# A change to a kernel

A Trainium2 kernel in Tile for eight cores. Each change is traced through the code before it is run; then its result is given, and at the end why.

## The inputs

From the reference program:

~~~python
D_MODEL = 1024
BATCH = 1
SEQ = 1024
DEPTH = 1
N_META = 16
EPS = 1e-6
MLA_HEADS = 8
Q_LORA_RANK = 384
KV_LORA_RANK = 256
QK_NOPE_DIM = 128
QK_ROPE_DIM = 64
V_HEAD_DIM = 128
MLA_WIDTH = MLA_HEADS * V_HEAD_DIM
ROPE_THETA = 10000.0
Q_BLOCK = 128
HGRN_KEY_DIM = 128
HGRN_HEADS = D_MODEL // HGRN_KEY_DIM
HGRN_VAL_DIM = D_MODEL // HGRN_HEADS
HGRN_K_WIDTH = HGRN_HEADS * HGRN_KEY_DIM
HGRN_V_WIDTH = HGRN_HEADS * HGRN_VAL_DIM
CHUNK = 64
SUB_CHUNK = 16
N_SUB = CHUNK // SUB_CHUNK
HGRN_PAD = CHUNK - N_META
D_FF = -(-8 * D_MODEL // (3 * 256)) * 256
IN_SIZES = [Q_LORA_RANK, KV_LORA_RANK, QK_ROPE_DIM,
            HGRN_K_WIDTH, HGRN_K_WIDTH, HGRN_K_WIDTH, HGRN_V_WIDTH, HGRN_V_WIDTH,
            D_MODEL, D_MODEL]
IN_WIDTH = int(sum(IN_SIZES))
IN_SPLIT = [int(v) for v in np.cumsum(IN_SIZES)[:-1]]
kernel_name = "hybrid_mla_hgrn2_gated_encoder"
_drawn_inputs = setup_float32
def setup_float32(seed: int = 0) -> dict:
    key = jax.random.key(0)
    ks = jax.random.split(key, 20)
    f32 = jnp.float32
    nrm = lambda k, shape, fan_in: jax.random.normal(k, shape, f32) * fan_in ** -0.5
    gain = lambda k, shape: 1.0 + 0.02 * jax.random.normal(k, shape, f32)
    return {
        "x": jax.random.normal(ks[0], (BATCH, SEQ, D_MODEL), f32),
        "meta_tokens": jax.random.normal(ks[1], (N_META, D_MODEL), f32),
        "g_mix_pre": gain(ks[2], (DEPTH, D_MODEL)),
        "w_in": nrm(ks[3], (DEPTH, D_MODEL, IN_WIDTH), D_MODEL),
        "g_cq": gain(ks[4], (DEPTH, Q_LORA_RANK)),
        "g_ckv": gain(ks[5], (DEPTH, KV_LORA_RANK)),
        "w_uq": nrm(ks[6], (DEPTH, Q_LORA_RANK, MLA_HEADS * (QK_NOPE_DIM + QK_ROPE_DIM)), Q_LORA_RANK),
        "w_ukv": nrm(ks[7], (DEPTH, KV_LORA_RANK, MLA_HEADS * (QK_NOPE_DIM + V_HEAD_DIM)), KV_LORA_RANK),
        "lb_logits": 0.1 * jax.random.normal(ks[8], (DEPTH + 1, 2, HGRN_K_WIDTH), f32),
        "g_hgrn": gain(ks[9], (DEPTH, HGRN_VAL_DIM)),
        "w_o": nrm(ks[10], (DEPTH, D_MODEL, D_MODEL), D_MODEL),
        "g_mix_post": gain(ks[11], (DEPTH, D_MODEL)),
        "g_ffn_pre": gain(ks[12], (DEPTH, D_MODEL)),
        "w_gate": nrm(ks[13], (DEPTH, D_MODEL, D_FF), D_MODEL),
        "w_up": nrm(ks[14], (DEPTH, D_MODEL, D_FF), D_MODEL),
        "w_down": nrm(ks[15], (DEPTH, D_FF, D_MODEL), D_FF),
        "g_ffn_post": gain(ks[16], (DEPTH, D_MODEL)),
    }
def setup_float32(seed=0):
    import zlib
    import numpy as np
    out = dict(_drawn_inputs(seed))
    spreads = {}
    factors = {'meta_tokens': 2.798,
     'g_cq': 8.0,
     'g_ckv': 8.0,
     'lb_logits': 22.475,
     'g_hgrn': 25.128,
     'g_mix_post': 3.428,
     'g_ffn_pre': 3.474,
     'g_ffn_post': 17.473}
    for name, (base, spread) in spreads.items():
        noise = np.random.default_rng([zlib.crc32(name.encode()), seed]).standard_normal(out[name].shape)
        drawn = base * np.exp(spread * noise) if base else spread * noise
        out[name] = __import__('jax').numpy.asarray(drawn.astype(out[name].dtype))
    for name, factor in factors.items():
        out[name] = (out[name] * factor).astype(out[name].dtype)
    return out
def setup_inputs():
    return {k: jnp.asarray(v).astype(jnp.bfloat16) for k, v in setup_float32(0).items()}
~~~

## The kernel

This version passes the check below. Parts that the changes do not touch are left out, as marked.

~~~python
import numpy as np
import concourse.bass as bass
from concourse import mybir
from concourse.kernels.custom_comms.mesh import (
    tile_mesh_allgather_device,
    tile_mesh_alltoall_device,
)
BF = mybir.dt.bfloat16
F32 = mybir.dt.float32
U8 = mybir.dt.uint8
HF = mybir.dt.float16
AF = mybir.ActivationFunctionType
OP = mybir.AluOpType
AX = mybir.AxisListType
GROUPS = [list(range(8))]
L, T, M = 1040, 1024, 16
D = 1024
DFF = 2816
EPS = 1e-6
NJ = 8
SCALE = 192.0 ** -0.5
ALL = ("core_a", "core_b", "hbm")
def input_shard_spec():
    return {"w_uq": (None, None, ALL), "w_ukv": (None, None, ALL), "lb_logits": (None, None, ALL)}
def _tables():
    inv = 10000.0 ** (-np.arange(0, 64, 2, dtype=np.float32) / 64)
    ang = np.arange(L, dtype=np.float32)[:, None] * inv[None, :].astype(np.float32)
    cos, sin = np.cos(ang).T, np.sin(ang).T
    return np.concatenate([cos, cos, -sin, sin], axis=0).astype(np.float32)
def _bytes(shape, dt):
    n = int(np.prod(shape[1:])) * {BF: 2, HF: 2, F32: 4, U8: 1}[dt]
    return (n + 31) // 32 * 32
class Region:
    def __init__(self, pool, base, limit, name):
        self.pool, self.off, self.end, self.name = pool, base, base + limit, name
    def __call__(self, name, shape, dt):
        n = _bytes(shape, dt)
        assert self.off + n <= self.end, (self.name, name, self.off + n - self.end)
        t = self.pool.tile(list(shape), dt, name=name, tag=name, offset=self.off)
        self.off += n
        return t
def kernel(tc, ins, outs):
    nc = tc.nc
    V, S, G, PE, SY = nc.vector, nc.scalar, nc.gpsimd, nc.tensor, nc.sync
# ... lines 45 to 58 left out
    mf = np.tile((same & (sidx <= tidx)).astype(np.uint8), (1, 4))
    mb = np.tile((same & (sidx >= tidx)).astype(np.uint8), (1, 4))
    mask_d = nc.inline_tensor(np.concatenate([mf, mb], axis=1), name="mask_tab")
    with tc.sbuf_pool(name="ar", bufs=1) as pool, tc.psum_pool(name="ps", bufs=1) as psp:
        E0, E_N = 0, 63488
# ... lines 64 to 66 left out
        RE = Region(pool, E0, E_N, "E")
        RH = Region(pool, H0, H_N, "H")
        RR = Region(pool, R0, R_N, "R")
        RC = Region(pool, C0, 212800 - C0, "C")
        def big(name):
            return psp.tile([128, 1024], F32, name=name, tag="big", bufs=3)
        def sml(name, shape, dt):
            return psp.tile(list(shape), dt, name=name, tag="sml", bufs=2)
        xt2 = []
        for j in range(0, NJ, 2):
            t = RE("x%d" % j, [128, 2, 1024], BF)
            SY.dma_start(t[:], x[j * 128:(j + 2) * 128, :].rearrange("(b p) d -> p b d", p=128))
            xt2.append(t)
        ident = RC("ident", [128, 128], BF)
        S.dma_start(ident[:], ident_d[:, :])
        vecs = RC("vecs", [12, 128], BF)
        S.dma_start(vecs[0:8, :], ins["g_mix_pre"][0].rearrange("(k p) -> k p", p=128))
        S.dma_start(vecs[8:12, :], ins["lb_logits"].rearrange("l d w -> (l d) w"))
        meta_x = RE("meta_x", [16, 1024], BF)
        S.dma_start(meta_x[:], ins["meta_tokens"][:, :])
        hnT = RE("hnT", [128, 8, L], HF)
        wh = RE("wh", [128, 8, 7 * 128], BF)
        w7 = w_in[:, 704:704 + 7168].rearrange("(k p) (s c) -> p k s c", p=128, s=7)
        wc = RE("wc", [128, 8, 768], BF)
        def load_head(s):
            SY.dma_start(wh[:, :, s * 128:(s + 1) * 128], w7[:, :, s, bass.ds(pid * 128, 128)])
        for s in (1, 2, 0):
            load_head(s)
        SY.dma_start(wc[:, :, 0:704], w_in[:, 0:704].rearrange("(k p) c -> p k c", p=128))
        vec2 = RC("vec2", [13, 128], BF)
        SY.dma_start(vec2[0:3, :], ins["g_cq"][0].rearrange("(k p) -> k p", p=128))
        SY.dma_start(vec2[3:5, :], ins["g_ckv"][0].rearrange("(k p) -> k p", p=128))
        SY.dma_start(vec2[5:13, :], ins["g_ffn_pre"][0].rearrange("(k p) -> k p", p=128))
# ... lines 100 to 102 left out
        foldT = RC("fold", [128, 64], BF)
# ... lines 104 to 106 left out
        wuq = RR("wuq", [128, 3, 256], BF)
        SY.dma_start(wuq[:, :, 0:192], ins["w_uq"][0].rearrange("(k p) c -> p k c", p=128))
        wukv = RR("wukv", [128, 2, 256], BF)
        SY.dma_start(wukv[:], ins["w_ukv"][0].rearrange("(k p) c -> p k c", p=128))
        rq = RR("rq", [128, T], F32)
# ... lines 112 to 114 left out
        ghg = RC("ghg", [128, 128], BF)
        SY.dma_start(ghg[:], ins["g_hgrn"][0].partition_broadcast(128))
        wo = RC("wo", [128, 8, 1024], BF)
        SY.dma_start(wo[:], ins["w_o"][0].rearrange("(k p) c -> p k c", p=128))
        hown = RC("hown", [128, 1024], BF)
        SY.dma_start(hown[:], x[bass.ds(pid * 128, 128), :])
        gpost = RC("gpost", [128, 1024], BF)
        SY.dma_start(gpost[:], ins["g_mix_post"][0].partition_broadcast(128))
        gpost2 = RC("gpost2", [128, 1024], BF)
        SY.dma_start(gpost2[:], ins["g_ffn_post"][0].partition_broadcast(128))
        ones = RC("ones", [128, 128], BF)
        G.memset(ones[:], 1.0)
        rst = RH("rst", [128, T], BF)
        G.memset(rst[:], 1.0)
        G.memset(rst[:].rearrange("p (n c) -> p n c", c=128)[:, :, 0:1], 0.0)
        gT_ps = sml("gT_ps", [128, 12], BF)
        PE.transpose(gT_ps[:], vecs[:, :], ident[0:12, 0:12])
        gmix = RC("gmix", [128, 12], F32)
        V.tensor_copy(gmix[:], gT_ps[:])
        lbd = RC("lbd", [128, 4], F32)
        V.tensor_tensor(lbd[:, 0:2], gmix[:, 8:10], gmix[:, 10:12], OP.subtract)
        V.tensor_tensor(lbd[:, 2:4], gmix[:, 10:12], gmix[:, 8:10], OP.subtract)
        lb = RC("lb", [128, 4], F32)
        S.activation(lb[:], lbd[:], AF.Sigmoid)
        noml = RC("noml", [128, 2], F32)
        V.tensor_scalar(noml[:], lb[:, 2:4], -1.0, None, OP.mult)
        mhalf = RC("mhalf", [128, 8], F32)
        G.memset(mhalf[:], -0.5)
        def rstd(o, i, eps):
            p, n = o.shape[0], o.shape[1]
            G.tensor_scalar(o, i, eps, None, OP.add)
            G.tensor_tensor(o, o, mhalf[0:p, 0:n], OP.pow)
        junk = RH("junk", [128, 1024], BF)
        ssx = RC("ssx", [128, 9], F32)
        rsx = RC("rsx", [128, 9], F32)
        gmb = gmix[:, 0:8].unsqueeze(2)
        identh = RC("identh", [128, 128], HF)
        V.tensor_copy(identh[:], ident[:])
        dg_ = [RC("dg%d" % i, [128, 128], HF) for i in range(3)]
        def norm_T(src, np_, idx, col):
            S.activation(junk[0:np_, :], src, AF.Square, accum_out=ssx[0:np_, idx:idx + 1])
            rstd(rsx[0:np_, idx:idx + 1], ssx[0:np_, idx:idx + 1], D * EPS)
            dg = dg_[idx % 3]
            V.tensor_scalar(dg[0:np_, 0:np_], identh[0:np_, 0:np_], rsx[0:np_, idx:idx + 1], 32.0, OP.mult, OP.mult)
            tp = big("tp%d" % idx)[:].rearrange("p (k t) -> p k t", k=8)
            for k in range(8):
                PE.matmul(tp[:, k, 0:np_], src[:, k * 128:(k + 1) * 128], dg[0:np_, 0:np_], start=True, stop=True)
            V.tensor_tensor(hnT[:, 0:7, col:col + np_], tp[:, 0:7, 0:np_], gmb[:, 0:7, :].broadcast_to([128, 7, np_]), OP.mult)
            for k in range(7, 8):
                S.activation(hnT[:, k, col:col + np_], tp[:, k, 0:np_], AF.Copy, scale=gmix[:, k:k + 1])
        norm_T(meta_x[:], 16, 8, 0)
        for j in range(NJ):
            norm_T(xt2[j // 2][:, j % 2, :], 128, j, M + 128 * j)
        sg_off = [RH.off, RH.off + 4160]
        sg = [RH("sg0", [128, L], F32), RH("sg1", [128, T], F32)]
        b_ = [RH("b0", [128, T], F32), RH("b1", [128, T], F32)]
        bm = RH("bm", [128, 16], F32)
        et_ = [RH("et%d" % i, [128, T], BF) for i in range(3)]
        lat_off = RH.off
        def late(nm):
            o, shp = {"kq1": (0, [128, T]), "th": (2048, [128, 8, 384]), "g1": (8192, [128, 8, 128])}[nm]
            return pool.tile(shp, BF, name="l_" + nm, tag="l_" + nm, offset=lat_off + o)
        kk_ = [RR("k0", [128, L], BF), RR("k1", [128, T], BF)]
        qT = RR("qT", [128, T], BF)
        def projT(s, name):
            ps = big(name)
            for h in range(2):
                for k in range(8):
                    PE.matmul(ps[:, h * 512:(h + 1) * 512], wh[:, k, s * 128:(s + 1) * 128],
                              hnT[:, k, M + h * 512:M + (h + 1) * 512], start=(k == 0), stop=(k == 7))
            return ps
# ... lines 186 to 214 left out
        gffT = RC("gffT", [128, 8], F32)
# ... lines 216 to 232 left out
        rsc = RR("rsc", [128, 2, 144], F32)
        lnc = RR("lnc", [128, 2, 144], F32)
        epc = RC("epc", [128, 2], F32)
        G.memset(epc[:, 0:1], 384 * EPS)
        G.memset(epc[:, 1:2], 256 * EPS)
        for i in range(2):
            S.activation(lnc[:, i, :], ssc[:, i, :], AF.Ln, bias=epc[:, i:i + 1])
            S.activation(rsc[:, i, :], lnc[:, i, :], AF.Exp, scale=-0.5)
        mine = RR("mine", [128, 6, 128], HF)
        cm = RR("cm", [128, 5, 16], HF)
        krT = RC("krT", [65, L], HF)
        G.memset(krT[64:65, :], 64.0)
        for c in range(5):
            r = rsc[:, 0 if c < 3 else 1, :]
            V.scalar_tensor_tensor(mine[:, c, :], pcs[c][:, 0:128], gc[:, c:c + 1], r[:, 0:128], OP.mult, OP.mult)
            V.scalar_tensor_tensor(cm[:, c, :], pcs[c][:, 128:144], gc[:, c:c + 1], r[:, 128:144], OP.mult, OP.mult)
        rkp = RR("rkp", [128, 144], HF)
        V.tensor_tensor(rkp[:], pcs[5], rk[:], OP.mult)
        pkr = sml("pkr", [64, 144], F32)
        PE.matmul(pkr[:], foldT[:], rkp[:], start=True, stop=True)
        G.memset(mine[64:128, 5, :], 0.0)
        V.tensor_copy(mine[0:64, 5, :], pkr[:, 0:128])
        V.tensor_copy(krT[0:64, 0:16], pkr[:, 128:144])
        every = RR("every", [128, 8, 768], HF)
# ... lines 257 to 261 left out
        tga = RC("tga", [128, 8, 128], BF)
# ... lines 263 to 267 left out
        for j2 in range(4):
# ... lines 269 to 295 left out
        dt_ = [pool.tile([128, T], F32, name="dt%d" % i, tag="dt%d" % i, offset=sg_off[i]) for i in range(2)]
        cnt = [0, 0]
        def dtmp():
            cnt[0] += 1
            return dt_[cnt[0] % 2]
        def etmp():
            cnt[1] += 1
            return et_[cnt[1] % 3]
        def v4(t):
            return t[:].rearrange("p (n b c) -> p n b c", b=4, c=32)
        def v3(t):
            return t[:].rearrange("p (m c) -> p m c", c=32)
        Asb, kstT, qI, Sbf = [], [], [], []
# ... lines 309 to 312 left out
        def SH(nm, d):
            if nm not in shoff:
                shoff[nm] = RH.off
                RH.off += 2048
                assert RH.off <= RH.end
            return pool.tile([128, T], BF, name="%s%d" % (nm, d), tag="%s%d" % (nm, d), offset=shoff[nm])
        dec = []
        def hgrn_dir(d):
# ... lines 321 to 371 left out
            G.tensor_copy(Km[:, :, r3], Db[:, :, r2])
            def mulb(o, i, m):
                V.tensor_tensor(v4(o), v4(i), m[:, :, :].unsqueeze(3).broadcast_to([128, 8, 4, 32]), OP.mult)
            qi = qibuf[d]
# ... lines 376 to 384 left out
            A = Abuf[d]
            G.memset(A[:], 0.0)
            for half in range(2):
# ... lines 388 to 407 left out
                V.copy_predicated(A[:, hs, :], masks[:, d * 512:(d + 1) * 512].rearrange("p (n c) -> p n c", n=4), pd[:])
            Asb.append(A)
            kt = ktbuf[d]
            tp = sml("ktp%d" % d, [128, 8, 128], BF)
            for n in range(8):
                PE.transpose(tp[:, n, :], kst[:, n * 128:(n + 1) * 128], ident[:])
            S.copy(kt[:], tp[:])
            kstT.append(kt)
        hgrn_dir(0)
        qn = RR("qn", [128, T], HF)
        qr = RR("qr", [65, T], HF)
        rqp = RR("rqp", [128, T], HF)
        knT = RR("knT", [128, L], HF)
        pq1 = big("pq1")
        pq2 = big("pq2")
        for h in range(2):
            for k in range(3):
                mv = every[:, 4 * h:4 * h + 4, k * 128:(k + 1) * 128]
                PE.matmul(pq1[:, h * 512:(h + 1) * 512], wuq[:, k, 0:128], mv, start=(k == 0), stop=(k == 2))
        for h in range(2):
            for k in range(3):
                mv = every[:, 4 * h:4 * h + 4, k * 128:(k + 1) * 128]
                PE.matmul(pq2[:, h * 512:(h + 1) * 512], wuq[:, k, 128:256], mv, start=(k == 0), stop=(k == 2))
        S.copy(qn[:], pq1[:])
        V.tensor_tensor(rqp[:], pq2[:], rq[:], OP.mult)
        pqr = big("pqr")
        for h in range(2):
            PE.matmul(pqr[0:64, h * 512:(h + 1) * 512], foldT[:], rqp[:, h * 512:(h + 1) * 512], start=True, stop=True)
        S.copy(qr[0:64, :], pqr[0:64, :])
        pk = big("pk")
        for h in range(2):
            for k in range(2):
                mv = every[:, 4 * h:4 * h + 4, 384 + k * 128:384 + (k + 1) * 128]
                PE.matmul(pk[:, h * 512:(h + 1) * 512], wukv[:, k, 0:128], mv, start=(k == 0), stop=(k == 1))
        pkm = sml("pkm", [128, 16], F32)
        for k in range(2):
            PE.matmul(pkm[:], wukv[:, k, 0:128], cm[:, 3 + k, :], start=(k == 0), stop=(k == 1))
        S.copy(knT[:, M:L], pk[:])
        V.tensor_copy(knT[:, 0:M], pkm[:])
        G.tensor_copy(krT[0:64, M:L].rearrange("p (r t) -> p r t", r=8), every[0:64, :, 640:768])
        vv = RC("vv", [128, 9, 129], BF)
        G.memset(vv[:, :, 128:129], 1.0)
        pv = big("pv")
        for n in range(8):
            for k in range(2):
                PE.matmul(pv[:, n * 128:(n + 1) * 128], every[:, n, 384 + k * 128:384 + (k + 1) * 128], wukv[:, k, 128:256],
                          start=(k == 0), stop=(k == 1))
        S.copy(vv[:, 0:8, 0:128], pv[:].rearrange("p (n c) -> p n c", n=8))
        pv2 = sml("pv2", [16, 128], F32)
        for k in range(2):
            PE.matmul(pv2[:], cm[:, 3 + k, :], wukv[:, k, 128:256], start=(k == 0), stop=(k == 1))
        V.tensor_copy(vv[0:16, 8, 0:128], pv2[:])
        mx = RC("mx", [128, 8], F32)
        mxm = RC("mxm", [128, 8], F32)
        nz = RC("nz", [128, 8, 65], BF)
        G.memset(nz[:], 0.0)
        psm = sml("psm", [128, 8, 16], F32)
        for j in range(8):
            c = slice(j * 128, (j + 1) * 128)
            ps = big("s1_%d" % j)
            for h in range(2):
                kc = slice(M + h * 512, M + (h + 1) * 512)
                PE.matmul(ps[:, h * 512:(h + 1) * 512], qn[:, c], knT[:, kc], start=True, stop=False)
                PE.matmul(ps[:, h * 512:(h + 1) * 512], qr[0:64, c], krT[0:64, kc], start=False, stop=True)
            V.tensor_reduce(mx[:, j:j + 1], ps[:], AX.X, OP.max)
            PE.matmul(psm[:, j, :], qn[:, c], knT[:, 0:M], start=True, stop=False)
            PE.matmul(psm[:, j, :], qr[0:64, c], krT[0:64, 0:M], start=False, stop=True)
        V.tensor_reduce(mxm[:], psm[:], AX.X, OP.max)
        V.tensor_tensor(mx[:], mx[:], mxm[:], OP.max)
        V.tensor_scalar(nz[:, :, 64], mx[:], -1.0 / 64, None, OP.mult)
        pmr = big("pmr")
        for j in range(8):
            PE.matmul(pmr[0:65, j * 128:(j + 1) * 128], nz[:, j, :], ident[:], start=True, stop=True)
        S.copy(qr[64:65, :], pmr[64:65, :])
        P = pool.tile([128, 9, T], BF, name="P", tag="P", offset=E0 + 45056)
        for n in range(9):
            kc = slice(M + n * 128, M + (n + 1) * 128) if n < 8 else slice(0, M)
            kp = 128 if n < 8 else M
            ps = big("s2_%d" % n)
            for h in range(2):
                c = slice(h * 512, (h + 1) * 512)
                PE.matmul(ps[0:kp, c], knT[:, kc], qn[:, c], start=True, stop=False)
                PE.matmul(ps[0:kp, c], krT[:, kc], qr[:, c], start=False, stop=True)
            S.activation(P[0:kp, n, :], ps[0:kp, :], AF.Exp, scale=SCALE)
        hgrn_dir(1)
        for d in range(2):
            St = RC("St%d" % d, [128, 128], F32)
            Sb = RC("Sb%d" % d, [128, 8, 128], BF)
            pu = big("pu%d" % d)
            for n in range(8):
                PE.matmul(pu[:, n * 128:(n + 1) * 128], kstT[d][:, n, :], vT[:, n, :], start=True, stop=True)
            if d == 0:
                tpm = sml("tpm", [16, 128], BF)
                PE.transpose(tpm[:], ksm[:], ident[:])
                kmT = RH("kmT", [16, 128], BF)
# ... lines 503 to 522 left out
        for n in range(8):
# ... lines 524 to 527 left out
            if n < 7:
                PE.matmul(o, qI[1][:, c], Sbf[1][:, n, :], start=False, stop=False)
            PE.matmul(o, qI[0][:, c], Sbf[0][:, n, :], start=False, stop=True)
        osq = RC("osq", [128, T], BF)
        S.activation(osq[:], po_[:], AF.Square)
        V.tensor_reduce(sso[:], osq[:].rearrange("p (n c) -> p n c", n=8), AX.X, OP.add)
        rstd(rso[:], sso[:], 128 * EPS)
        for n in range(8):
            V.scalar_tensor_tensor(rr[:, n, :], po_[:, n * 128:(n + 1) * 128], rso[:, n:n + 1], Gt[:, n, :], OP.mult, OP.mult)
        ma_off = RC.off
        RC.off += 768
        mixT = RC("mixT", [128, 8, 128], BF)
        rsm = RC("rsm", [128, 8], F32)
        tps = None
        ptm = sml("ptm", [128, 8, 128], BF)
        for j in range(8):
            c = slice(j * 128, (j + 1) * 128)
            po = sml("po_a%d" % j, [128, 129], F32) if False else big("po_a%d" % j)[:, 0:129]
            for n in range(9):
                kp = 128 if n < 8 else M
                PE.matmul(po[:], P[0:kp, n, c], vv[0:kp, n, :], start=(n == 0), stop=(n == 8))
            V.reciprocal(rsm[:, j:j + 1], po[:, 128:129])
            ma = pool.tile([128, 128], BF, name="ma%d" % j, tag="ma%d" % j, offset=ma_off + 256 * (j % 3))
            V.scalar_tensor_tensor(ma[:], po[:, 0:128], rsm[:, j:j + 1], tga[:, j, :], OP.mult, OP.mult)
            V.tensor_tensor(ma[:], ma[:], rr[:, j, :], OP.add)
            PE.transpose(ptm[:, j, :], ma[:], ident[:])
        S.copy(mixT[:], ptm[:])
        mixR = RC("mixR", [128, 8, 128], BF)
        tile_mesh_alltoall_device(tc, mixR[:], mixT[:], replica_groups=GROUPS)
        wg = pool.tile([128, 8, DFF], BF, name="wg", tag="wg", offset=E0)
        wu = pool.tile([128, 8, DFF], BF, name="wu", tag="wu", offset=H0)
        wd = pool.tile([128, 22, 1024], BF, name="wd", tag="wd", offset=R0)
# ... lines 560 to 563 left out
        for k in range(0, 8, 2):
            SY.dma_start(wg[:, k:k + 2, :], wgs[:, k:k + 2, :])
        for k in range(0, 8, 2):
            SY.dma_start(wu[:, k:k + 2, :], wus[:, k:k + 2, :])
        for k in range(0, 22, 4):
            e = min(22, k + 4)
            SY.dma_start(wd[:, k:e, :], wds[:, k:e, :])
        H2 = Region(pool, E0 + 45056, E_N - 45056, "H2")
        def j2(i):
            return pool.tile([128, 1024], BF, name="j2_%d" % i, tag="j2_%d" % i, offset=h2t_end)
        h2t_end = H2.off + 4096 + 2048 + 2048
        py = big("py")
        for h in range(2):
            for k in range(8):
                PE.matmul(py[:, h * 512:(h + 1) * 512], mixR[:, k, :], wo[:, k, h * 512:(h + 1) * 512], start=(k == 0), stop=(k == 7))
        st = RC("st", [128, 6], F32)
        S.activation(j2(0)[:], py[:], AF.Square, accum_out=st[:, 0:1])
        rstd(st[:, 1:2], st[:, 0:1], D * EPS)
        V.tensor_scalar(st[:, 1:2], st[:, 1:2], 32.0, None, OP.mult)
        h2 = H2("h2", [128, 1024], F32)
        V.scalar_tensor_tensor(h2[:], py[:], st[:, 1:2], gpost[:], OP.mult, OP.mult)
        V.tensor_tensor(h2[:], h2[:], hown[:], OP.add)
        h2b = H2("h2b", [128, 1024], BF)
        V.tensor_copy(h2b[:], h2[:])
        S.activation(j2(1)[:], h2[:], AF.Square, accum_out=st[:, 2:3])
        rstd(st[:, 3:4], st[:, 2:3], D * EPS)
        V.tensor_scalar(st[:, 3:4], st[:, 3:4], 32.0, None, OP.mult)
        pt = sml("pt", [128, 8, 128], BF)
        for k in range(8):
            PE.transpose(pt[:, k, :], h2b[:, k * 128:(k + 1) * 128], ident[:])
        h2T = H2("h2T", [128, 8, 128], BF)
        V.tensor_tensor(h2T[:], pt[:], gffT[:, :].unsqueeze(2).broadcast_to([128, 8, 128]), OP.mult)
        acc = big("acc")
        ffT = H2("ffT", [128, 22, 128], BF)
        for i, (f0, fn) in enumerate(fch):
            pgu = big("pgu%d" % i)
            for k in range(8):
                PE.matmul(pgu[:, 0:fn], h2T[:, k, :], wg[:, k, f0:f0 + fn], start=(k == 0), stop=(k == 7))
            for k in range(8):
                PE.matmul(pgu[:, 512:512 + fn], h2T[:, k, :], wu[:, k, f0:f0 + fn], start=(k == 0), stop=(k == 7))
            sl = pool.tile([128, 512], BF, name="sil%d" % i, tag="sil%d" % i, offset=H2.off + 2048 * (i % 2))
            S.activation(sl[:, 0:fn], pgu[:, 0:fn], AF.Silu, scale=st[:, 3:4])
            ff = pool.tile([128, 512], BF, name="ff%d" % i, tag="ff%d" % i, offset=H2.off + 2048 * (i % 2) + 1024)
            V.scalar_tensor_tensor(ff[:, 0:fn], pgu[:, 512:512 + fn], st[:, 3:4], sl[:, 0:fn], OP.mult, OP.mult)
            nt = fn // 128
            ptf = sml("ptf%d" % i, [128, 4, 128], BF)
            for u in range(nt):
                PE.transpose(ptf[:, u, :], ff[:, u * 128:(u + 1) * 128], ident[:])
            V.tensor_copy(ffT[:, 4 * i:4 * i + nt, :], ptf[:, 0:nt, :])
            for u in range(nt):
                f = 4 * i + u
                for h in range(2):
                    PE.matmul(acc[:, h * 512:(h + 1) * 512], ffT[:, f, :], wd[:, f, h * 512:(h + 1) * 512],
                              start=(f == 0), stop=(f == 21))
        S.activation(j2(2)[:], acc[:], AF.Square, accum_out=st[:, 4:5])
        rstd(st[:, 5:6], st[:, 4:5], D * EPS)
        V.tensor_scalar(st[:, 5:6], st[:, 5:6], 32.0, None, OP.mult)
        of = pool.tile([128, 1024], F32, name="of", tag="of", offset=E0 + 2048)
        V.scalar_tensor_tensor(of[:], acc[:], st[:, 5:6], gpost2[:], OP.mult, OP.mult)
        ob = pool.tile([128, 1024], BF, name="ob", tag="ob", offset=E0)
        V.tensor_tensor(ob[:], of[:], h2[:], OP.add)
        print("SBUF left", {r.name: r.end - r.off for r in (RE, RH, RR, RC, H2)})
        oall = pool.tile([128, 8, 1024], BF, name="oall", tag="oall", offset=H0)
        tile_mesh_allgather_device(tc, oall[:], ob[:], "R p f -> S p R f", replica_groups=GROUPS)
        SY.dma_start(out[0].rearrange("(r p) f -> p r f", p=128), oall[:])
~~~

## The check

Each version is built for the chip and then run in the instruction-level simulator with its race detector on. The run must end, and the outputs must be finite and agree with the reference within bounds. A version can fail by a data race, a semaphore race, a deadlock, NaN or inf, wrong values, a read of memory that it has not written, or a refusal by the build. The simulator fills memory that was never written with NaN and refuses most reads of bytes that still belong to an earlier tile. Tile gives a tile its slot at its first write; tiles of one tag take their slots in the order in which the code first writes them, while other ready work may be reordered; a deadlock over slots is found when the kernel is built.

## Change 1, to the kernel above

~~~diff
--- before.py
+++ after.py
@@ -72,18 +72,24 @@
             return psp.tile([128, 1024], F32, name=name, tag="big", bufs=3)
         def sml(name, shape, dt):
             return psp.tile(list(shape), dt, name=name, tag="sml", bufs=2)
-        xt2 = []
-        for j in range(0, NJ, 2):
-            t = RE("x%d" % j, [128, 2, 1024], BF)
-            SY.dma_start(t[:], x[j * 128:(j + 2) * 128, :].rearrange("(b p) d -> p b d", p=128))
-            xt2.append(t)
+        xt = [None] * NJ
+        def load_x(eng, j, n):
+            t = RE("x%d" % j, [128, n, 1024], BF)
+            eng.dma_start(t[:], x[j * 128:(j + n) * 128, :].rearrange("(b p) d -> p b d", p=128))
+            for i in range(n):
+                xt[j + i] = t[:, i, :]
         ident = RC("ident", [128, 128], BF)
+        vecs = RC("vecs", [12, 128], BF)
+        meta_x = RE("meta_x", [16, 1024], BF)
+        load_x(SY, 0, 1)
         S.dma_start(ident[:], ident_d[:, :])
-        vecs = RC("vecs", [12, 128], BF)
         S.dma_start(vecs[0:8, :], ins["g_mix_pre"][0].rearrange("(k p) -> k p", p=128))
+        load_x(SY, 1, 1)
+        load_x(SY, 2, 2)
         S.dma_start(vecs[8:12, :], ins["lb_logits"].rearrange("l d w -> (l d) w"))
-        meta_x = RE("meta_x", [16, 1024], BF)
         S.dma_start(meta_x[:], ins["meta_tokens"][:, :])
+        load_x(SY, 4, 2)
+        load_x(SY, 6, 2)
         hnT = RE("hnT", [128, 8, L], HF)
         wh = RE("wh", [128, 8, 7 * 128], BF)
         w7 = w_in[:, 704:704 + 7168].rearrange("(k p) (s c) -> p k s c", p=128, s=7)
@@ -122,6 +128,8 @@
         SY.dma_start(gpost[:], ins["g_mix_post"][0].partition_broadcast(128))
         gpost2 = RC("gpost2", [128, 1024], BF)
         SY.dma_start(gpost2[:], ins["g_ffn_post"][0].partition_broadcast(128))
+        G.tensor_scalar(gpost[:], gpost[:], 32.0, None, OP.mult)
+        G.tensor_scalar(gpost2[:], gpost2[:], 32.0, None, OP.mult)
         ones = RC("ones", [128, 128], BF)
         G.memset(ones[:], 1.0)
         rst = RH("rst", [128, T], BF)
@@ -131,19 +139,11 @@
         PE.transpose(gT_ps[:], vecs[:, :], ident[0:12, 0:12])
         gmix = RC("gmix", [128, 12], F32)
         V.tensor_copy(gmix[:], gT_ps[:])
-        lbd = RC("lbd", [128, 4], F32)
-        V.tensor_tensor(lbd[:, 0:2], gmix[:, 8:10], gmix[:, 10:12], OP.subtract)
-        V.tensor_tensor(lbd[:, 2:4], gmix[:, 10:12], gmix[:, 8:10], OP.subtract)
-        lb = RC("lb", [128, 4], F32)
-        S.activation(lb[:], lbd[:], AF.Sigmoid)
-        noml = RC("noml", [128, 2], F32)
-        V.tensor_scalar(noml[:], lb[:, 2:4], -1.0, None, OP.mult)
         mhalf = RC("mhalf", [128, 8], F32)
         G.memset(mhalf[:], -0.5)
         def rstd(o, i, eps):
             p, n = o.shape[0], o.shape[1]
-            G.tensor_scalar(o, i, eps, None, OP.add)
-            G.tensor_tensor(o, o, mhalf[0:p, 0:n], OP.pow)
+            G.scalar_tensor_tensor(o, i, eps, mhalf[0:p, 0:n], OP.add, OP.pow)
         junk = RH("junk", [128, 1024], BF)
         ssx = RC("ssx", [128, 9], F32)
         rsx = RC("rsx", [128, 9], F32)
@@ -162,9 +162,17 @@
             V.tensor_tensor(hnT[:, 0:7, col:col + np_], tp[:, 0:7, 0:np_], gmb[:, 0:7, :].broadcast_to([128, 7, np_]), OP.mult)
             for k in range(7, 8):
                 S.activation(hnT[:, k, col:col + np_], tp[:, k, 0:np_], AF.Copy, scale=gmix[:, k:k + 1])
-        norm_T(meta_x[:], 16, 8, 0)
         for j in range(NJ):
-            norm_T(xt2[j // 2][:, j % 2, :], 128, j, M + 128 * j)
+            norm_T(xt[j], 128, j, M + 128 * j)
+            if j == 3:
+                norm_T(meta_x[:], 16, 8, 0)
+        lbd = RC("lbd", [128, 4], F32)
+        V.tensor_tensor(lbd[:, 0:2], gmix[:, 8:10], gmix[:, 10:12], OP.subtract)
+        V.tensor_tensor(lbd[:, 2:4], gmix[:, 10:12], gmix[:, 8:10], OP.subtract)
+        lb = RC("lb", [128, 4], F32)
+        S.activation(lb[:], lbd[:], AF.Sigmoid)
+        noml = RC("noml", [128, 2], F32)
+        V.tensor_scalar(noml[:], lb[:, 2:4], -1.0, None, OP.mult)
         sg_off = [RH.off, RH.off + 4160]
         sg = [RH("sg0", [128, L], F32), RH("sg1", [128, T], F32)]
         b_ = [RH("b0", [128, T], F32), RH("b1", [128, T], F32)]
@@ -240,8 +248,7 @@
             S.activation(rsc[:, i, :], lnc[:, i, :], AF.Exp, scale=-0.5)
         mine = RR("mine", [128, 6, 128], HF)
         cm = RR("cm", [128, 5, 16], HF)
-        krT = RC("krT", [65, L], HF)
-        G.memset(krT[64:65, :], 64.0)
+        krT = RC("krT", [64, L], HF)
         for c in range(5):
             r = rsc[:, 0 if c < 3 else 1, :]
             V.scalar_tensor_tensor(mine[:, c, :], pcs[c][:, 0:128], gc[:, c:c + 1], r[:, 0:128], OP.mult, OP.mult)
@@ -414,81 +421,6 @@
             S.copy(kt[:], tp[:])
             kstT.append(kt)
         hgrn_dir(0)
-        qn = RR("qn", [128, T], HF)
-        qr = RR("qr", [65, T], HF)
-        rqp = RR("rqp", [128, T], HF)
-        knT = RR("knT", [128, L], HF)
-        pq1 = big("pq1")
-        pq2 = big("pq2")
-        for h in range(2):
-            for k in range(3):
-                mv = every[:, 4 * h:4 * h + 4, k * 128:(k + 1) * 128]
-                PE.matmul(pq1[:, h * 512:(h + 1) * 512], wuq[:, k, 0:128], mv, start=(k == 0), stop=(k == 2))
-        for h in range(2):
-            for k in range(3):
-                mv = every[:, 4 * h:4 * h + 4, k * 128:(k + 1) * 128]
-                PE.matmul(pq2[:, h * 512:(h + 1) * 512], wuq[:, k, 128:256], mv, start=(k == 0), stop=(k == 2))
-        S.copy(qn[:], pq1[:])
-        V.tensor_tensor(rqp[:], pq2[:], rq[:], OP.mult)
-        pqr = big("pqr")
-        for h in range(2):
-            PE.matmul(pqr[0:64, h * 512:(h + 1) * 512], foldT[:], rqp[:, h * 512:(h + 1) * 512], start=True, stop=True)
-        S.copy(qr[0:64, :], pqr[0:64, :])
-        pk = big("pk")
-        for h in range(2):
-            for k in range(2):
-                mv = every[:, 4 * h:4 * h + 4, 384 + k * 128:384 + (k + 1) * 128]
-                PE.matmul(pk[:, h * 512:(h + 1) * 512], wukv[:, k, 0:128], mv, start=(k == 0), stop=(k == 1))
-        pkm = sml("pkm", [128, 16], F32)
-        for k in range(2):
-            PE.matmul(pkm[:], wukv[:, k, 0:128], cm[:, 3 + k, :], start=(k == 0), stop=(k == 1))
-        S.copy(knT[:, M:L], pk[:])
-        V.tensor_copy(knT[:, 0:M], pkm[:])
-        G.tensor_copy(krT[0:64, M:L].rearrange("p (r t) -> p r t", r=8), every[0:64, :, 640:768])
-        vv = RC("vv", [128, 9, 129], BF)
-        G.memset(vv[:, :, 128:129], 1.0)
-        pv = big("pv")
-        for n in range(8):
-            for k in range(2):
-                PE.matmul(pv[:, n * 128:(n + 1) * 128], every[:, n, 384 + k * 128:384 + (k + 1) * 128], wukv[:, k, 128:256],
-                          start=(k == 0), stop=(k == 1))
-        S.copy(vv[:, 0:8, 0:128], pv[:].rearrange("p (n c) -> p n c", n=8))
-        pv2 = sml("pv2", [16, 128], F32)
-        for k in range(2):
-            PE.matmul(pv2[:], cm[:, 3 + k, :], wukv[:, k, 128:256], start=(k == 0), stop=(k == 1))
-        V.tensor_copy(vv[0:16, 8, 0:128], pv2[:])
-        mx = RC("mx", [128, 8], F32)
-        mxm = RC("mxm", [128, 8], F32)
-        nz = RC("nz", [128, 8, 65], BF)
-        G.memset(nz[:], 0.0)
-        psm = sml("psm", [128, 8, 16], F32)
-        for j in range(8):
-            c = slice(j * 128, (j + 1) * 128)
-            ps = big("s1_%d" % j)
-            for h in range(2):
-                kc = slice(M + h * 512, M + (h + 1) * 512)
-                PE.matmul(ps[:, h * 512:(h + 1) * 512], qn[:, c], knT[:, kc], start=True, stop=False)
-                PE.matmul(ps[:, h * 512:(h + 1) * 512], qr[0:64, c], krT[0:64, kc], start=False, stop=True)
-            V.tensor_reduce(mx[:, j:j + 1], ps[:], AX.X, OP.max)
-            PE.matmul(psm[:, j, :], qn[:, c], knT[:, 0:M], start=True, stop=False)
-            PE.matmul(psm[:, j, :], qr[0:64, c], krT[0:64, 0:M], start=False, stop=True)
-        V.tensor_reduce(mxm[:], psm[:], AX.X, OP.max)
-        V.tensor_tensor(mx[:], mx[:], mxm[:], OP.max)
-        V.tensor_scalar(nz[:, :, 64], mx[:], -1.0 / 64, None, OP.mult)
-        pmr = big("pmr")
-        for j in range(8):
-            PE.matmul(pmr[0:65, j * 128:(j + 1) * 128], nz[:, j, :], ident[:], start=True, stop=True)
-        S.copy(qr[64:65, :], pmr[64:65, :])
-        P = pool.tile([128, 9, T], BF, name="P", tag="P", offset=E0 + 45056)
-        for n in range(9):
-            kc = slice(M + n * 128, M + (n + 1) * 128) if n < 8 else slice(0, M)
-            kp = 128 if n < 8 else M
-            ps = big("s2_%d" % n)
-            for h in range(2):
-                c = slice(h * 512, (h + 1) * 512)
-                PE.matmul(ps[0:kp, c], knT[:, kc], qn[:, c], start=True, stop=False)
-                PE.matmul(ps[0:kp, c], krT[:, kc], qr[:, c], start=False, stop=True)
-            S.activation(P[0:kp, n, :], ps[0:kp, :], AF.Exp, scale=SCALE)
         hgrn_dir(1)
         for d in range(2):
             St = RC("St%d" % d, [128, 128], F32)
@@ -534,21 +466,95 @@
         rstd(rso[:], sso[:], 128 * EPS)
         for n in range(8):
             V.scalar_tensor_tensor(rr[:, n, :], po_[:, n * 128:(n + 1) * 128], rso[:, n:n + 1], Gt[:, n, :], OP.mult, OP.mult)
-        ma_off = RC.off
-        RC.off += 768
+        qn = RR("qn", [128, T], HF)
+        qr = RR("qr", [64, T], HF)
+        rqp = RR("rqp", [128, T], HF)
+        knT = RR("knT", [128, L], HF)
+        pq1 = big("pq1")
+        pq2 = big("pq2")
+        for h in range(2):
+            for k in range(3):
+                mv = every[:, 4 * h:4 * h + 4, k * 128:(k + 1) * 128]
+                PE.matmul(pq1[:, h * 512:(h + 1) * 512], wuq[:, k, 0:128], mv, start=(k == 0), stop=(k == 2))
+        for h in range(2):
+            for k in range(3):
+                mv = every[:, 4 * h:4 * h + 4, k * 128:(k + 1) * 128]
+                PE.matmul(pq2[:, h * 512:(h + 1) * 512], wuq[:, k, 128:256], mv, start=(k == 0), stop=(k == 2))
+        S.copy(qn[:], pq1[:])
+        V.tensor_tensor(rqp[:], pq2[:], rq[:], OP.mult)
+        pqr = big("pqr")
+        for h in range(2):
+            PE.matmul(pqr[0:64, h * 512:(h + 1) * 512], foldT[:], rqp[:, h * 512:(h + 1) * 512], start=True, stop=True)
+        S.copy(qr[:, :], pqr[0:64, :])
+        pk = big("pk")
+        for h in range(2):
+            for k in range(2):
+                mv = every[:, 4 * h:4 * h + 4, 384 + k * 128:384 + (k + 1) * 128]
+                PE.matmul(pk[:, h * 512:(h + 1) * 512], wukv[:, k, 0:128], mv, start=(k == 0), stop=(k == 1))
+        pkm = sml("pkm", [128, 16], F32)
+        for k in range(2):
+            PE.matmul(pkm[:], wukv[:, k, 0:128], cm[:, 3 + k, :], start=(k == 0), stop=(k == 1))
+        S.copy(knT[:, M:L], pk[:])
+        V.tensor_copy(knT[:, 0:M], pkm[:])
+        G.tensor_copy(krT[0:64, M:L].rearrange("p (r t) -> p r t", r=8), every[0:64, :, 640:768])
+        vv = RC("vv", [128, 9, 128], BF)
+        pv = big("pv")
+        for n in range(8):
+            for k in range(2):
+                PE.matmul(pv[:, n * 128:(n + 1) * 128], every[:, n, 384 + k * 128:384 + (k + 1) * 128], wukv[:, k, 128:256],
+                          start=(k == 0), stop=(k == 1))
+        S.copy(vv[:, 0:8, 0:128], pv[:].rearrange("p (n c) -> p n c", n=8))
+        pv2 = sml("pv2", [16, 128], F32)
+        for k in range(2):
+            PE.matmul(pv2[:], cm[:, 3 + k, :], wukv[:, k, 128:256], start=(k == 0), stop=(k == 1))
+        V.tensor_copy(vv[0:16, 8, 0:128], pv2[:])
+        psm = sml("psm", [128, 8, 16], F32)
+        for j in range(8):
+            c = slice(j * 128, (j + 1) * 128)
+            PE.matmul(psm[:, j, :], qn[:, c], knT[:, 0:M], start=True, stop=False)
+            PE.matmul(psm[:, j, :], qr[:, c], krT[:, 0:M], start=False, stop=True)
+        sm_ = RC("sm_", [128, 8, 16], F32)
+        V.tensor_copy(sm_[:], psm[:])
+        mxm = RC("mxm", [128, 8], F32)
+        V.tensor_reduce(mxm[:], sm_[:], AX.X, OP.max)
+        mx = RC("mx", [128, 8], F32)
+        nb = RC("nb", [128, 8], F32)
+        zs = RC("zs", [128, 8, 2], F32)
+        rsm = RC("rsm", [128, 8], F32)
+        AT = Region(pool, E0 + 45056, E_N - 45056, "AT")
+        Pb = [AT.off + 2112 * i for i in range(3)]
+        Tb = [AT.off + 3 * 2112 + 2304 * i for i in range(3)]
+        mab = [AT.off + 3 * (2112 + 2304) + 256 * i for i in range(3)]
         mixT = RC("mixT", [128, 8, 128], BF)
-        rsm = RC("rsm", [128, 8], F32)
-        tps = None
         ptm = sml("ptm", [128, 8, 128], BF)
         for j in range(8):
             c = slice(j * 128, (j + 1) * 128)
-            po = sml("po_a%d" % j, [128, 129], F32) if False else big("po_a%d" % j)[:, 0:129]
+            ps = big("s_%d" % j)
+            for h in range(2):
+                kc = slice(M + h * 512, M + (h + 1) * 512)
+                PE.matmul(ps[:, h * 512:(h + 1) * 512], qn[:, c], knT[:, kc], start=True, stop=False)
+                PE.matmul(ps[:, h * 512:(h + 1) * 512], qr[:, c], krT[:, kc], start=False, stop=True)
+            V.tensor_reduce(mx[:, j:j + 1], ps[:], AX.X, OP.max)
+            V.tensor_scalar(nb[:, j:j + 1], mx[:, j:j + 1], mxm[:, j:j + 1], -SCALE, OP.max, OP.mult)
+            P = pool.tile([128, L], BF, name="P%d" % j, tag="P%d" % j, offset=Pb[j % 3])
+            S.activation(P[:, 0:T], ps[:], AF.Exp, scale=SCALE, bias=nb[:, j:j + 1], accum_out=zs[:, j, 0:1])
+            S.activation(P[:, T:L], sm_[:, j, :], AF.Exp, scale=SCALE, bias=nb[:, j:j + 1], accum_out=zs[:, j, 1:2])
+            tq = psp.tile([128, 2, 8, 128], BF, name="tq%d" % j, tag="big", bufs=3)
+            for n in range(8):
+                PE.transpose(tq[:, 0, n, :], P[:, n * 128:(n + 1) * 128], ident[:])
+            PE.transpose(tq[0:M, 1, 4, :], P[:, T:L], ident[:])
+            PT = pool.tile([128, 9, 128], BF, name="PT%d" % j, tag="PT%d" % j, offset=Tb[j % 3])
+            S.copy(PT[:, 0:4, :], tq[:, 0, 0:4, :])
+            V.tensor_copy(PT[:, 4:8, :], tq[:, 0, 4:8, :])
+            V.tensor_copy(PT[0:M, 8, :], tq[0:M, 1, 4, :])
+            po = tq[:, 1, 0:2, :].rearrange("p a b -> p (a b)").bitcast(F32)
             for n in range(9):
                 kp = 128 if n < 8 else M
-                PE.matmul(po[:], P[0:kp, n, c], vv[0:kp, n, :], start=(n == 0), stop=(n == 8))
-            V.reciprocal(rsm[:, j:j + 1], po[:, 128:129])
-            ma = pool.tile([128, 128], BF, name="ma%d" % j, tag="ma%d" % j, offset=ma_off + 256 * (j % 3))
-            V.scalar_tensor_tensor(ma[:], po[:, 0:128], rsm[:, j:j + 1], tga[:, j, :], OP.mult, OP.mult)
+                PE.matmul(po, PT[0:kp, n, :], vv[0:kp, n, :], start=(n == 0), stop=(n == 8))
+            V.tensor_tensor(rsm[:, j:j + 1], zs[:, j, 0:1], zs[:, j, 1:2], OP.add)
+            V.reciprocal(rsm[:, j:j + 1], rsm[:, j:j + 1])
+            ma = pool.tile([128, 128], BF, name="ma%d" % j, tag="ma%d" % j, offset=mab[j % 3])
+            V.scalar_tensor_tensor(ma[:], po, rsm[:, j:j + 1], tga[:, j, :], OP.mult, OP.mult)
             V.tensor_tensor(ma[:], ma[:], rr[:, j, :], OP.add)
             PE.transpose(ptm[:, j, :], ma[:], ident[:])
         S.copy(mixT[:], ptm[:])
@@ -565,6 +571,7 @@
             SY.dma_start(wg[:, k:k + 2, :], wgs[:, k:k + 2, :])
         for k in range(0, 8, 2):
             SY.dma_start(wu[:, k:k + 2, :], wus[:, k:k + 2, :])
+        G.tensor_copy(wd[:, 0:22, 0:1], mixR[:, 0, 0:22].unsqueeze(2))
         for k in range(0, 22, 4):
             e = min(22, k + 4)
             SY.dma_start(wd[:, k:e, :], wds[:, k:e, :])
@@ -573,26 +580,34 @@
             return pool.tile([128, 1024], BF, name="j2_%d" % i, tag="j2_%d" % i, offset=h2t_end)
         h2t_end = H2.off + 4096 + 2048 + 2048
         py = big("py")
+        st = RC("st", [128, 12], F32)
+        t1 = H2("t1", [128, 1024], F32)
+        h2b = H2("h2b", [128, 1024], BF)
+        h2T = H2("h2T", [128, 8, 128], BF)
+        def norm_stats(ps, o, jk):
+            S.activation(jk[:, 0:512], ps[:, 0:512], AF.Square, accum_out=st[:, o + 1:o + 2])
+            G.tensor_scalar(st[:, o + 2:o + 3], st[:, o + 1:o + 2], D * EPS, None, OP.add)
+            S.activation(jk[:, 512:1024], ps[:, 512:1024], AF.Square, accum_out=st[:, o + 3:o + 4])
+            G.scalar_tensor_tensor(st[:, o:o + 1], st[:, o + 3:o + 4], st[:, o + 2:o + 3], mhalf[:, 0:1], OP.add, OP.pow)
         for h in range(2):
             for k in range(8):
                 PE.matmul(py[:, h * 512:(h + 1) * 512], mixR[:, k, :], wo[:, k, h * 512:(h + 1) * 512], start=(k == 0), stop=(k == 7))
-        st = RC("st", [128, 6], F32)
-        S.activation(j2(0)[:], py[:], AF.Square, accum_out=st[:, 0:1])
-        rstd(st[:, 1:2], st[:, 0:1], D * EPS)
-        V.tensor_scalar(st[:, 1:2], st[:, 1:2], 32.0, None, OP.mult)
-        h2 = H2("h2", [128, 1024], F32)
-        V.scalar_tensor_tensor(h2[:], py[:], st[:, 1:2], gpost[:], OP.mult, OP.mult)
-        V.tensor_tensor(h2[:], h2[:], hown[:], OP.add)
-        h2b = H2("h2b", [128, 1024], BF)
-        V.tensor_copy(h2b[:], h2[:])
-        S.activation(j2(1)[:], h2[:], AF.Square, accum_out=st[:, 2:3])
-        rstd(st[:, 3:4], st[:, 2:3], D * EPS)
-        V.tensor_scalar(st[:, 3:4], st[:, 3:4], 32.0, None, OP.mult)
+        norm_stats(py, 0, j2(0))
         pt = sml("pt", [128, 8, 128], BF)
-        for k in range(8):
-            PE.transpose(pt[:, k, :], h2b[:, k * 128:(k + 1) * 128], ident[:])
-        h2T = H2("h2T", [128, 8, 128], BF)
-        V.tensor_tensor(h2T[:], pt[:], gffT[:, :].unsqueeze(2).broadcast_to([128, 8, 128]), OP.mult)
+        for h in range(2):
+            c = slice(h * 512, (h + 1) * 512)
+            V.scalar_tensor_tensor(t1[:, c], py[:, c], st[:, 0:1], gpost[:, c], OP.mult, OP.mult)
+            V.tensor_tensor(h2b[:, c], t1[:, c], hown[:, c], OP.add)
+            for k in range(4 * h, 4 * h + 4):
+                PE.transpose(pt[:, k, :], h2b[:, k * 128:(k + 1) * 128], ident[:])
+        for h in range(2):
+            k = slice(4 * h, 4 * h + 4)
+            V.tensor_tensor(h2T[:, k, :], pt[:, k, :], gffT[:, k].unsqueeze(2).broadcast_to([128, 4, 128]), OP.mult)
+        S.activation(j2(1)[:], h2b[:], AF.Square, accum_out=st[:, 5:6])
+        rstd(st[:, 4:5], st[:, 5:6], D * EPS)
+        V.tensor_scalar(st[:, 4:5], st[:, 4:5], 32.0, None, OP.mult)
+        G.tensor_tensor(t1[:], t1[:], hown[:], OP.add)
+        h2 = t1
         acc = big("acc")
         ffT = H2("ffT", [128, 22, 128], BF)
         for i, (f0, fn) in enumerate(fch):
@@ -602,26 +617,26 @@
             for k in range(8):
                 PE.matmul(pgu[:, 512:512 + fn], h2T[:, k, :], wu[:, k, f0:f0 + fn], start=(k == 0), stop=(k == 7))
             sl = pool.tile([128, 512], BF, name="sil%d" % i, tag="sil%d" % i, offset=H2.off + 2048 * (i % 2))
-            S.activation(sl[:, 0:fn], pgu[:, 0:fn], AF.Silu, scale=st[:, 3:4])
+            S.activation(sl[:, 0:fn], pgu[:, 0:fn], AF.Silu, scale=st[:, 4:5])
             ff = pool.tile([128, 512], BF, name="ff%d" % i, tag="ff%d" % i, offset=H2.off + 2048 * (i % 2) + 1024)
-            V.scalar_tensor_tensor(ff[:, 0:fn], pgu[:, 512:512 + fn], st[:, 3:4], sl[:, 0:fn], OP.mult, OP.mult)
+            V.scalar_tensor_tensor(ff[:, 0:fn], pgu[:, 512:512 + fn], st[:, 4:5], sl[:, 0:fn], OP.mult, OP.mult)
             nt = fn // 128
             ptf = sml("ptf%d" % i, [128, 4, 128], BF)
             for u in range(nt):
                 PE.transpose(ptf[:, u, :], ff[:, u * 128:(u + 1) * 128], ident[:])
             V.tensor_copy(ffT[:, 4 * i:4 * i + nt, :], ptf[:, 0:nt, :])
-            for u in range(nt):
-                f = 4 * i + u
-                for h in range(2):
+            for h in range(2):
+                for u in range(nt):
+                    f = 4 * i + u
                     PE.matmul(acc[:, h * 512:(h + 1) * 512], ffT[:, f, :], wd[:, f, h * 512:(h + 1) * 512],
                               start=(f == 0), stop=(f == 21))
-        S.activation(j2(2)[:], acc[:], AF.Square, accum_out=st[:, 4:5])
-        rstd(st[:, 5:6], st[:, 4:5], D * EPS)
-        V.tensor_scalar(st[:, 5:6], st[:, 5:6], 32.0, None, OP.mult)
-        of = pool.tile([128, 1024], F32, name="of", tag="of", offset=E0 + 2048)
-        V.scalar_tensor_tensor(of[:], acc[:], st[:, 5:6], gpost2[:], OP.mult, OP.mult)
+        norm_stats(acc, 8, j2(2))
         ob = pool.tile([128, 1024], BF, name="ob", tag="ob", offset=E0)
-        V.tensor_tensor(ob[:], of[:], h2[:], OP.add)
+        t2 = pool.tile([128, 1024], F32, name="t2", tag="t2", offset=E0 + 2048)
+        for h in range(2):
+            c = slice(h * 512, (h + 1) * 512)
+            V.scalar_tensor_tensor(t2[:, c], acc[:, c], st[:, 8:9], gpost2[:, c], OP.mult, OP.mult)
+            V.tensor_tensor(ob[:, c], t2[:, c], h2[:, c], OP.add)
         print("SBUF left", {r.name: r.end - r.off for r in (RE, RH, RR, RC, H2)})
         oall = pool.tile([128, 8, 1024], BF, name="oall", tag="oall", offset=H0)
         tile_mesh_allgather_device(tc, oall[:], ob[:], "R p f -> S p R f", replica_groups=GROUPS)
~~~

### Trace

1. Hunks in order.
   - The x loads become `load_x`, with tiles x0, x1, x2, x4 and x6 in RE; vecs and meta_x are allocated earlier.
   - gpost and gpost2 are multiplied by 32 on GpSimd.
   - The lbd/lb/noml block moves behind the norms; `rstd` becomes one `G.scalar_tensor_tensor`; the meta norm moves to j == 3.
   - krT and qr lose row 64.
   - Attention moves behind the HGRN part. It now runs per query block, with a softmax along the free dimension: new tiles sm_, nb, zs, P0..7, PT0..7 in SBUF and tq (tag "big"); vv is 128 wide.
   - A write into `wd` comes before its DMAs.
   - `norm_stats` replaces two of the norms, st has 12 columns, and h2 becomes t1.
   - The down-projection swaps its h and u loops; t2 and ob are written in halves.

2. x loads. The tiles cover j = 0; 1; 2,3; 4,5; 6,7, so all eight `xt` entries are filled. Bytes: 2048+2048+3*4096 = 16384, equal to the four old tiles of 4096. With n=1, "(b p) d" gives b=1, p=128. `xt[j]` is a [128,1024] view, as `norm_T` slices it.

3. Meta norm at j == 3. Index 8 uses dg2. The previous user is j=2 and the next is j=5; Tile orders these on the shared tile. The meta norm writes and reads only dg2[0:16,0:16], and j=5 rewrites the whole of dg2. hnT columns 0:16 are still written before the projections in code order.

4. The lb block. Does anything read lb or noml before its new place? `norm_T` uses gmix, mhalf, identh and dg, and neither lb nor noml. No printed line between the old place and the new one reads them.

5. `rstd`: (i + eps) ^ -0.5 with in1 = mhalf[0:p,0:n], the same value as the two old operations. All operands are fp32 in SBUF, so GpSimd can reach them. For rso, n=8 matches mhalf's 8 columns. Whether GpSimd accepts this opcode with add and pow is something the Trainium skill does not say; pow and add were each already executed there. This remains a build risk.

6. The factor 32. `gpost *= 32` is exact in bf16. In `norm_stats(py, 0, ...)`: st1 = first half sum, st2 = st1 + D*EPS, st3 = second half, st0 = (st3+st2)^-0.5. Multiplied by 32*g this is the old scale. For acc, o=8 uses columns 8..11 of 12. st4 keeps its explicit 32. The statistic now squares the bf16 h2b, a rounding difference only.

7. Space. RC: vv goes from 2336 to 2304, nz 1056 and ma 768 go; sm_ adds 512, nb 32, zs 64, st 32. The net is -1216 bytes. krT and qr keep their bytes per partition. RR has the same tiles, in the same order. AT: 3*2112 + 3*2304 + 768 = 14016 of 18432. H2: 8192 + 5632 (ffT) + 4096 (sil/ff) = 17920 of 18432.

8. Attention moved. Does a later tile lie on bytes of `every`, `rq` or `wuq`, which now live longer? Of hgrn_dir and of the state part, some lines are left out; the printed tiles there (SH, dt_, kmT) lie in RH and St, Sb in RC. No printed line there overlaps; wd, at R0, does lie on their bytes, but its first write comes after their last reads in the code.

9. Scores. psm holds eight groups of two matmuls in one bank. Each group finishes before the next `start=True`, so the cleared bits harm nothing. `sm_` copies it out, and mxm is the maximum over 16. nb = max(mx, mxm) * -SCALE, so the exponent is SCALE*(s - max) ≤ 0: finite. zs[:, j, 0] and zs[:, j, 1] are written by the two accumulator outputs before their sum, and the sum is at least about 1.

10. Slots of "big", 3 of two banks each. From a fresh start s_0 takes A, tq0 B, s_1 C, tq1 A after the Exp of s_0. s_j is released by the Exp, which needs nothing of tq_j; tq_j is released by the read into `ma`. At j=7 the same holds. No cycle. "sml" holds psm, then ptm; the loop uses no other. The projections before (pq1, pq2, pqr, pk, pv) are released by their copies in turn.

11. tq layout. tq[:,0] is 8*128*2 = 2048 bytes, bank 0. tq[:,1] is bank 1: po takes slots 0:2, 512 bytes = 128 fp32; the meta transpose takes slot 4, bytes 1024 to 1279. Transposes are bf16 in and out, with unit step and even runs, so each element lands at its own address.

12. Does po's `start=True` spoil slot 4? The Trainium skill's PSUM page says that only bits are cleared, not data. Could the meta transpose, which clears the bank's bits, land between the po matmuls? `V.tensor_copy(PT[0:M, 8, :], tq[0:M, 1, 4, :])` comes after that transpose and before po in the code, and touches po's bank. Tile serializes two engines on one bank of a tensor, so po's first matmul follows that read and hence the transpose. Bits stay whole across n = 0..8.

13. Bank collision in bank 0: `S.copy(PT[:, 0:4, :], ...)` and `V.tensor_copy(PT[:, 4:8, :], ...)` both read it. The skill counts read against read as a collision, but the same bank serialization orders the pair. po's reader on VectorE comes after the ninth matmul.

14. Unwritten bytes. PT[:, 8, :] is written on 16 partitions and read with kp=16; vv[0:16,8] likewise. P columns 0:1024 and 1024:1040 are both written. krT row 64 is gone, and so are its readers: all use 64 rows.

15. Rotation. P3 lies on P0's bytes, PT3 on PT0's, ma3 on ma0's. Each is a separate tile; its first write waits for the release of the earlier one, which comes after that one's transposes or matmuls, already ahead in the code.

16. The `wd` touch: out [128,22,1], in mixR[:,0,0:22] unsqueezed to [128,22,1], both SBUF. It writes column 0 of rows 0..21. The DMAs for k = 0,4,..,20 overwrite all 22 rows, ordered by WAW. It waits for mixR; the exchange needs only mixT, so no wait loops back.

17. Post part. S reads py[:,0:512] while PE fills the other bank. t1 is scaled, h2b = t1 + hown is read from t1, and only afterwards in code does `G.tensor_tensor(t1, t1, hown)` update it; WAR is tracked. j2(1) lies under ffT but is written before it. j2(2) waits for ffT's last reads. pt is read after all eight transposes, with shapes [128,4,128].

18. Loop swap: for each h, start is f=0 and stop f=21; the two halves are separate banks. t2 (E0+2048) and ob (E0) lie on wg, whose matmuls are over once acc is complete.

19. Weighing: no certain fault follows from the printed lines. The riskiest new access is po sharing a bank with the meta transpose; it is closed by the `V.tensor_copy(PT[0:M, 8, :], ...)` read between them. What remains open is acceptance of the GpSimd opcode and the left-out lines of step 8. The forecast is a pass.

Verdict before the run: it passes the check (chance of passing: 75 in 100).

### Result

The version was refused by the build.

~~~text
ValueError: I-184: Engine Pool is invalid for TensorScalarPtr instruction. Must be DVE. A scalar_tensor_tensor runs only on the Vector engine (DVE), and the compiler refuses the program. Use nc.vector.scalar_tensor_tensor
~~~

## Trying a fix

Step 5 raised this as a build risk but left it open: I-184 refuses a scalar_tensor_tensor on engine Pool, whatever its operations. `rstd` and the last line of `norm_stats` both issue `G.scalar_tensor_tensor`. Each needs separate GpSimd instructions, because add and pow already ran there as `tensor_scalar` and `tensor_tensor`.

~~~diff
--- before.py
+++ after.py
@@ -144,5 +144,6 @@
         def rstd(o, i, eps):
             p, n = o.shape[0], o.shape[1]
-            G.scalar_tensor_tensor(o, i, eps, mhalf[0:p, 0:n], OP.add, OP.pow)
+            G.tensor_scalar(o, i, eps, None, OP.add)
+            G.tensor_tensor(o, o, mhalf[0:p, 0:n], OP.pow)
         junk = RH("junk", [128, 1024], BF)
         ssx = RC("ssx", [128, 9], F32)
@@ -589,5 +590,6 @@
             G.tensor_scalar(st[:, o + 2:o + 3], st[:, o + 1:o + 2], D * EPS, None, OP.add)
             S.activation(jk[:, 512:1024], ps[:, 512:1024], AF.Square, accum_out=st[:, o + 3:o + 4])
-            G.scalar_tensor_tensor(st[:, o:o + 1], st[:, o + 3:o + 4], st[:, o + 2:o + 3], mhalf[:, 0:1], OP.add, OP.pow)
+            G.tensor_tensor(st[:, o:o + 1], st[:, o + 3:o + 4], st[:, o + 2:o + 3], OP.add)
+            G.tensor_tensor(st[:, o:o + 1], st[:, o:o + 1], mhalf[:, 0:1], OP.pow)
         for h in range(2):
             for k in range(8):
~~~

No printed GpSimd line then uses the refused instruction, and both statistics keep their values: add first, then the power -0.5. No tile is added, so the space totals stand. The build stopped early, so the attention rewrite, the fp32 view of `tq` and the longer lives of `every` and `rq` are still untested; a fault there would show only now. That hidden part carries most of the remaining risk. Chance of passing: 77 in 100.

The patched version passed the check.

The run confirms that the build takes both GpSimd pairs and that the rest of change 1 passes with them; it was not run on a chip. The patch cures the fault and gives up only the fusion, one more Pool instruction per use. Before the run, "Each needs separate GpSimd instructions" is too strong: the run shows that these pairs pass, not that no other cure exists. The pair in `rstd` is the passing kernel's own; of the pair in `norm_stats` only the power is, since no printed line of that kernel has an add as a `G.tensor_tensor`. No run tested either hunk alone.

## Why change 1 failed

The rule that decides is the build's own: a `scalar_tensor_tensor` is refused on Pool, and the message makes no exception for the operations inside it. The kernel before the change was protected because its `rstd` gave Pool one `tensor_scalar` and one `tensor_tensor`, and every printed fused call in it was a `V.` call.

The trace in hindsight. Step 5 stopped short. It had the right line, and set down "Whether GpSimd accepts this opcode" as open, then leaned on "pow and add were each already executed there". That supports the ALU operations, not the fused instruction. The printed hint was the split in the old `rstd`, beside fused calls that all stood on `V`. The code alone made refusal a suspicion; only the message settles it. Step 19 kept the point open but called a hazard that step 12 had closed the riskiest, and its forecast of a pass was false.

Step 6 checked the arithmetic of `norm_stats` and never visited the engine of its last line, the second use. Step 16 holds: the exchange "needs only mixT", and the touch reads mixR, the exchange's result, which comes first, so no cycle follows.

To carry over. When a change fuses two GpSimd instructions into one, check that the fused instruction itself is allowed on that engine; a `scalar_tensor_tensor` is accepted on VectorE only, even where its two ALU operations already run on GpSimd.
